# A change to a kernel

A Trainium2 kernel in Tile for eight cores. Each change is traced through the code before it is run; then its result is given, and at the end why.

## The inputs

From the reference program:

~~~python
D_MODEL = 1024
BATCH = 1
SEQ = 1024
DEPTH = 1
DEC_BATCH = 1
DEC_SEQ = 1024
PAST_LEN = 128
GRID_W = 64
N_ATTN_HEADS = 8
ATTN_HEAD_DIM = 64
D_ATTN = N_ATTN_HEADS * ATTN_HEAD_DIM
WIN_ROWS_MAX = 8
WIN_COLS = 16
D_SSD = D_MODEL
SSD_HEAD_DIM = 64
N_SSD_HEADS = D_SSD // SSD_HEAD_DIM
SSD_GROUPS = 2
SSD_HEADS_PER_GROUP = N_SSD_HEADS // SSD_GROUPS
SSD_STATE = 128
SSD_CONV_W = 5
SSD_CHUNK = 128
D_XBC = D_SSD + 2 * SSD_GROUPS * SSD_STATE
DT_MIN = 1e-3
DT_MAX = 1e-1
D_MIX = D_ATTN + D_SSD
D_IN = 3 * D_ATTN + D_SSD + D_XBC + 2 * N_SSD_HEADS
D_FF = 2816
FFN_CONV_W = 3
EPS = 1e-6
kernel_name = 'hybrid_natten_ssd_encoder'
_drawn_inputs = setup_float32
def setup_float32(seed: int = 0) -> dict:
    key = jax.random.key(0)
    ks = jax.random.split(key, 24)
    f32 = jnp.float32
    def nrm(k, shape, scale):
        return jax.random.normal(k, shape, f32) * scale
    def gain(k, shape):
        return 1.0 + 0.05 * jax.random.normal(k, shape, f32)
    dt0 = jnp.exp(jax.random.uniform(ks[12], (DEPTH, 2, N_SSD_HEADS), f32, math.log(DT_MIN), math.log(DT_MAX)))
    return {
        'x_prompt': nrm(ks[0], (BATCH, SEQ, D_MODEL), 1.0),
        'x_sample': nrm(ks[1], (DEC_BATCH, DEC_SEQ, D_MODEL), 1.0),
        'norm_mix_pre': gain(ks[2], (DEPTH, D_MODEL)),
        'norm_mix_post': gain(ks[3], (DEPTH, D_MODEL)),
        'w_in': nrm(ks[4], (DEPTH, D_MODEL, D_IN), D_MODEL ** -0.5),
        'attn_rpb': nrm(ks[5], (DEPTH, N_ATTN_HEADS, 2 * WIN_ROWS_MAX - 1, 2 * WIN_COLS - 1), 0.02),
        'attn_out_norm': gain(ks[6], (DEPTH, D_ATTN)),
        'ssd_conv_w': nrm(ks[7], (DEPTH, SSD_CONV_W, D_XBC), SSD_CONV_W ** -0.5),
        'ssd_conv_b': nrm(ks[8], (DEPTH, D_XBC), 0.02),
        'ssd_dt_bias': dt0 + jnp.log(-jnp.expm1(-dt0)),
        'ssd_a_log': jnp.log(jax.random.uniform(ks[9], (DEPTH, 2, N_SSD_HEADS), f32, 1.0, 16.0)),
        'ssd_d': gain(ks[10], (DEPTH, N_SSD_HEADS)),
        'ssd_norm': gain(ks[11], (DEPTH, D_SSD)),
        'w_out': nrm(ks[13], (DEPTH, D_MIX, D_MODEL), D_MIX ** -0.5),
        'norm_ffn_pre': gain(ks[14], (DEPTH, D_MODEL)),
        'norm_ffn_post': gain(ks[15], (DEPTH, D_MODEL)),
        'w_gate': nrm(ks[16], (DEPTH, D_MODEL, D_FF), D_MODEL ** -0.5),
        'w_up': nrm(ks[17], (DEPTH, D_MODEL, D_FF), D_MODEL ** -0.5),
        'ffn_conv_w': nrm(ks[18], (DEPTH, FFN_CONV_W, D_FF), FFN_CONV_W ** -0.5),
        'ffn_conv_b': nrm(ks[19], (DEPTH, D_FF), 0.02),
        'w_down': nrm(ks[20], (DEPTH, D_FF, D_MODEL), D_FF ** -0.5),
    }
def setup_float32(seed=0):
    import zlib
    import numpy as np
    out = dict(_drawn_inputs(seed))
    spreads = {}
    factors = {'attn_rpb': 6.246, 'ssd_d': 3.333, 'ffn_conv_b': 5.063, 'ssd_conv_b': 3.192}
    for name, (base, spread) in spreads.items():
        noise = np.random.default_rng([zlib.crc32(name.encode()), seed]).standard_normal(out[name].shape)
        drawn = base * np.exp(spread * noise) if base else spread * noise
        out[name] = __import__('jax').numpy.asarray(drawn.astype(out[name].dtype))
    for name, factor in factors.items():
        out[name] = (out[name] * factor).astype(out[name].dtype)
    return out
def setup_inputs():
    return {k: jnp.asarray(v).astype(jnp.bfloat16) for k, v in setup_float32(0).items()}
~~~

## The kernel

This version passes the check below.

~~~python
import numpy as np
import ml_dtypes
import concourse.bass as bass
from concourse import mybir
from concourse.kernels.custom_comms.operand import DstId, remote_transfer
from concourse.kernels.custom_comms.subchip_allgather import plan
from concourse.libnrt import PhysicalAddress
BF = mybir.dt.bfloat16
F32 = mybir.dt.float32
AF = mybir.ActivationFunctionType
ALU = mybir.AluOpType
AX = mybir.AxisListType
SYNC = mybir.DependencyInfo(mybir.DependencyClass.Sync, mybir.DependencyReason.DATA)
NOSYNC = mybir.DependencyInfo(mybir.DependencyClass.NoSync, mybir.DependencyReason.DATA)
EPS = 1e-6
SEQ = 1024
DM = 1024
DFF = 2816
NF = DFF // 128
NEG = -30000.0
C_Q, C_K, C_V, C_DT, C_X, C_Z = 0, 128, 256, 384, 392, 776
NW = 1032
def input_shard_spec():
    return {}
def _const_bf():
    p = np.arange(128)
    q = p % 64
    start = np.clip(q - 8, 0, 48)
    kc = np.arange(64)
    inside = (kc[None, :] >= start[:, None]) & (kc[None, :] < start[:, None] + 16)
    cmask = np.where(inside, 0.0, NEG).astype(np.float32)
    return cmask.astype(ml_dtypes.bfloat16)
def _const_f32():
    p = np.arange(128)
    tu = (p[:, None] <= p[None, :]).astype(np.float32)
    tl = (p[:, None] >= p[None, :]).astype(np.float32)
    ones = np.ones((128, 128), np.float32)
    k = np.arange(128)
    m24 = ((k[:, None] < 24) & (k[:, None] % 8 == np.arange(8)[None, :])).astype(np.float32)
    half = np.full((128, 1), -0.5, np.float32)
    return np.concatenate([tu, tl, ones, m24, half], axis=1)
def _const_rows():
    out = np.zeros((96, 8, 1024), np.float32)
    for k in range(24):
        out[k, k % 8, :] = -1.0
    pair = (np.arange(1024) % 128) // 2
    for i in range(64):
        out[24 + i, 0:4, :] = np.where(pair < i, NEG, 0.0)
        out[24 + i, 4:8, :] = np.where(pair > i, NEG, 0.0)
    return out.astype(ml_dtypes.bfloat16)
def _const_l():
    out = np.zeros((128, 1024), np.float32)
    out[0:24] = 1.0
    pair = (np.arange(1024) % 128) // 2
    for i in range(64):
        out[56 + i] = pair == i
    return out.astype(ml_dtypes.bfloat16)
def _const_edge():
    m = np.ones((8, 4), np.float32)
    m[0, 0] = m[0, 2] = 0.0
    m[7, 1] = m[7, 3] = 0.0
    return m
def kernel(tc, ins, outs):
    nc = tc.nc
    V, S, G, T = nc.vector, nc.scalar, nc.gpsimd, nc.tensor
    groups = [list(range(8))]
    pid = nc.partition_id()
    quarter = pid % 4
    grp = quarter // 2
    par = pid % 2
    cbf_d = nc.inline_tensor(_const_bf(), name="cbf")
    cf_d = nc.inline_tensor(_const_f32(), name="cf32")
    crow_d = nc.inline_tensor(_const_rows(), name="crow")
    lrow_d = nc.inline_tensor(_const_l(), name="lrow")
    cedge_d = nc.inline_tensor(_const_edge(), name="cedge")
    toep_d = nc.dram_tensor("toep", [64, 30 * 127], BF)
    def w2(name):
        return ins[name][0]
    def chain(prev, cur):
        if prev is not None:
            tc.add_manual_dep(cur.ins, prev.ins.name, NOSYNC, reason="bank order")
        return cur
    with (
        tc.tile_pool(name="persist", bufs=1) as pp,
        tc.tile_pool(name="psum", bufs=2, space=bass.MemoryType.PSUM) as psp,
    ):
        def ps(tag, shape, dt=F32):
            return psp.tile(shape, dt, name="ps_" + tag, tag=tag)
        def exchange(dst, src, **how):
            with tc.collective(replica_groups=groups, shared_outs=[dst], sems=1) as cc:
                inc = cc.remote_dma_broadcast_einops(dst, src, remote_sem=cc.sems[0], **how)
                cc.wait_inc(cc.sems[0], inc, acquire=[dst])
        ident = pp.tile([128, 128], BF, name="ident")[:]
        ones = pp.tile([128, 128], BF, name="ones")[:]
        cmask = pp.tile([128, 64], BF, name="cmask")[:]
        cf = pp.tile([128, 393], F32, name="cf_s")
        tu, tl, onesf, m24 = cf[:, 0:128], cf[:, 128:256], cf[:, 256:384], cf[:, 384:392]
        wout = pp.tile([128, 12, 1024], BF, name="wout", tag="wo")
        vecs = pp.tile([128, 64], F32, name="vecs")
        gb = pp.tile([128, 16], BF, name="gb")
        vecf = pp.tile([128, 88], F32, name="vecf")
        gpost = pp.tile([128, 1024], BF, name="gpost")
        xT = pp.tile([128, 8, 2, 130], BF, name="xT")
        RA = pp.tile([128, 8, 130], BF, name="RA")
        RS = pp.tile([128, 8, 260], BF, name="RS")
        MS = pp.tile([128, 8, 2, 130], BF, name="MS")
        sqa = pp.tile([128, 2, 4, 130], BF, name="sqa")
        epst = pp.tile([128, 1], F32, name="epst")
        nhalf = pp.tile([128, 1], F32, name="nhalf")
        V.memset(nhalf[:], -0.5)
        V.memset(epst[:], EPS)
        poolX = tc.tile_pool(name="xbuf", bufs=1, side="right")
        px = poolX.__enter__()
        poolA = tc.tile_pool(name="mixA", bufs=1, side="right")
        pa = poolA.__enter__()
        poolB = tc.tile_pool(name="mixB", bufs=1)
        pb = poolB.__enter__()
        xs_t = px.tile([128, 8, 1024], BF, name="xs_t", tag="xs")
        W = pa.tile([128, 8, NW], BF, name="W")
        hT = pa.tile([128, 8, 1024], BF, name="hT")
        raw = pa.tile([128, 3, 1028], BF, name="raw")
        rows0 = pb.tile([8, 128], BF, name="rows0")
        def vec_rows(name):
            return ins[name][0].rearrange("(r p) -> r p", p=128)
        G.dma_start(out=rows0[:], in_=vec_rows("norm_mix_pre"))
        win = w2("w_in").rearrange("(k p) c -> p k c", p=128)
        G.dma_start(out=W[:, :, 0:128], in_=win[:, :, bass.ds(quarter * 128, 128)])
        G.memset(ident, 1.0)
        G.affine_select(out=ident, in_=ident, pattern=[[1, 128]], compare_op=ALU.is_equal, fill=0.0,
                        base=0, channel_multiplier=-1)
        S.preload_act_table_set("natural_log_exp_and_others")
        V.memset(ones, 1.0)
        def load_w(c0, n, off):
            nc.sync.dma_start(out=W[:, :, c0:c0 + n], in_=win[:, :, off])
        with tc.If(pid < 4) as cmp:
            for t in range(8):
                nc.sync.dma_start(out=xs_t[:, t, :], in_=ins["x_prompt"][0, t * 128:(t + 1) * 128, :])
        with cmp.Else():
            for t in range(8):
                nc.sync.dma_start(out=xs_t[:, t, :], in_=ins["x_sample"][0, t * 128:(t + 1) * 128, :])
        load_w(C_K, 128, bass.ds(quarter * 128 + 512, 128))
        load_w(C_V, 128, bass.ds(quarter * 128 + 1024, 128))
        load_w(C_DT, 4, bass.ds(quarter * 4 + 4096, 4))
        load_w(C_DT + 4, 4, bass.ds(quarter * 4 + 4112, 4))
        dtp_raw = pb.tile([128, 2, 2, 4], BF, name="dtp_raw")
        nc.sync.dma_start(out=dtp_raw[:, 0], in_=w2("ssd_dt_bias")[:, bass.ds(quarter * 4, 4)].partition_broadcast(128))
        nc.sync.dma_start(out=dtp_raw[:, 1], in_=w2("ssd_a_log")[:, bass.ds(quarter * 4, 4)].partition_broadcast(128))
        nc.sync.dma_start(out=cf[:], in_=cf_d[:, :])
        load_w(C_X + 256, 128, bass.ds(grp * 128 + par * 256 + 3584, 128))
        load_w(C_X, 256, bass.ds(quarter * 256 + 2560, 256))
        rows2 = pb.tile([88, 128], BF, name="rows2")
        rpbs = pb.tile([30, 127], BF, name="rpbs")
        V.memset(rpbs[:], 0.0)
        G.dma_start(out=rpbs[:, 48:79], in_=w2("attn_rpb").rearrange("h a b -> (h a) b")[bass.ds(quarter * 30, 30), :])
        G.dma_start(out=cmask, in_=cbf_d[:, :])
        G.dma_start(out=toep_d[:, :].rearrange("q (r c) -> r q c", r=30),
                    in_=rpbs[:].unsqueeze(1).to_broadcast([30, 64, 127]))
        rows1 = pb.tile([64, 128], BF, name="rows1")
        V.memset(rows1[:], 0.0)
        def rowload(dst, r0, n, src):
            G.dma_start(out=dst[r0:r0 + n, :], in_=src)
        cwv, cbv = w2("ssd_conv_w"), ins["ssd_conv_b"][0]
        offs = [quarter * 256, quarter * 256 + 128, grp * 128 + par * 256 + 1024]
        for i, o in enumerate(offs):
            rowload(rows1, 8 + 5 * i, 5, cwv[:, bass.ds(o, 128)])
            rowload(rows1, 28 + i, 1, cbv[bass.ds(o, 128)].unsqueeze(0))
        rowload(rows1, 32, 4, vec_rows("attn_out_norm"))
        rowload(rows1, 36, 8, vec_rows("ssd_norm"))
        rowload(rows1, 44, 8, vec_rows("norm_mix_post"))
        rowload(rows1, 52, 8, vec_rows("norm_ffn_pre"))
        bias = pb.tile([128, 15, 64], BF, name="bias")
        for h in range(2):
            src = bass.AP(toep_d, 63 + h * 15 * 127, [[30 * 127 - 1, 64], [127, 15], [1, 64]])
            G.dma_start(out=bias[64 * h:64 * h + 64, :, :], in_=src)
        load_w(C_Z, 256, bass.ds(quarter * 256 + 1536, 256))
        dsk = pb.tile([128, 2], BF, name="dsk")
        dvec = ins["ssd_d"][0]
        for h in range(2):
            src = dvec[bass.ds(quarter * 4, 4)].rearrange("(a b) -> b a", b=2)[h:h + 1, :]
            nc.sync.dma_start(out=dsk[64 * h:64 * h + 64, :], in_=src.partition_broadcast(64).squeeze(1))
        L = pb.tile([128, 1024], BF, name="L")
        qblk_t = pp.tile([128, 2, 8, 130], BF, name="qblk", tag="sq")
        qblk = qblk_t[:].rearrange("p a b c -> p (a b c)")[:, 0:2048].rearrange("p (r q) -> p r q", r=16)
        xtp = pb.tile([128, 8, 2, 384], BF, name="xtp")
        MA = pb.tile([128, 8, 130], BF, name="MA")
        V.memset(qblk, 0.0)
        for c in range(3):
            G.memset(raw[:, c, 0:2], 0.0)
            G.memset(raw[:, c, 1026:1028], 0.0)
        G.memset(xtp[:], 0.0)
        for t in (MA, MS):
            G.memset(t[:], 0.0)
        xres = pb.tile([128, 2, 1024], BF, name="xres")
        xh = pb.tile([4, 1024], BF, name="xh")
        edge = pb.tile([4, 1], F32, name="edge")
        fcw = w2("ffn_conv_w").rearrange("t (f p) -> t f p", p=128)
        for t in range(3):
            rowload(rows2, 22 * t, 22, fcw[t])
        rowload(rows2, 66, 22, vec_rows("ffn_conv_b"))
        g8 = pb.tile([128, 8], F32, name="g8")
        pg8 = ps("o", [128, 8], BF)
        ss = pb.tile([128, 8], F32, name="ss")
        zs = pb.tile([128, 2, 1024], BF, name="zs")
        rstd = pb.tile([128, 8], F32, name="rstd")
        def scale_w(c0, c1, after=None):
            for k in range(8):
                chain(after, V.tensor_scalar(out=W[:, k, c0:c1], in0=W[:, k, c0:c1], scalar1=g8[:, k:k + 1], scalar2=None, op0=ALU.mult))
        copies, lastt = [], [None]
        def front(t):
            xn = xs_t[:, t, :]
            if t not in (1, 3):
                S.activation(out=zs[:, 0, :], in_=xn, func=AF.Square, accum_out=ss[:, t:t + 1])
            else:
                V.scalar_tensor_tensor(out=zs[:, 1, :], in0=xn, scalar=1.0, in1=xn, op0=ALU.mult, op1=ALU.mult,
                                       accum_out=ss[:, t:t + 1])
            S.activation(out=ss[:, t:t + 1], in_=ss[:, t:t + 1], func=AF.Ln, bias=epst[:], scale=1.0 / DM)
            S.activation(out=rstd[:, t:t + 1], in_=ss[:, t:t + 1], func=AF.Exp, scale=-0.5)
            chain(copies[t - 2] if t >= 2 else None,
                  V.tensor_scalar(out=xn, in0=xn, scalar1=rstd[:, t:t + 1], scalar2=None, op0=ALU.mult))
            pt = ps("tp", [128, 8, 128], BF)
            for k in range(8):
                lastt[0] = T.transpose(out=pt[:, k, :], in_=xn[:, k * 128:(k + 1) * 128], identity=ident)
            copies.append(V.tensor_copy(out=hT[:, :, t * 128:(t + 1) * 128], in_=pt[:]))
            return copies[-1]
        last_mm = [None]
        def proj(c0, half):
            p = ps("pj", [128, 512])
            for k in range(8):
                last_mm[0] = T.matmul(out=p[:], lhsT=W[:, k, c0:c0 + 128], rhs=hT[:, k, half * 512:(half + 1) * 512],
                         start=(k == 0), stop=(k == 7))
            return p
        kT = pb.tile([128, 1024], BF, name="kT")
        VE = pb.tile([128, 8, 128], BF, name="VE")
        VO = pb.tile([128, 7, 128], BF, name="VO")
        dx = pb.tile([128, 8, 8], F32, name="dx")
        dtb = pb.tile([128, 8], F32, name="dtb")
        av = pb.tile([128, 8], F32, name="av")
        def b8(ap, n=8):
            return ap.unsqueeze(1).to_broadcast([128, n, 8])
        def vproj(t0, n):
            p = ps("pj", [128, 3, 136])
            prev = None
            for t in range(n):
                for k in range(8):
                    tok = (t0 + t) * 128
                    prev = chain(prev, T.matmul(out=p[:, t, :], lhsT=hT[:, k, tok:tok + 128],
                                                rhs=W[:, k, C_V:C_V + 136], start=(k == 0), stop=(k == 7)))
            S.activation(out=VE[:, t0:t0 + n, :], in_=p[:, 0:n, 0:128], func=AF.Copy)
            V.tensor_tensor(out=dx[:, t0:t0 + n, :], in0=p[:, 0:n, 128:136], in1=b8(dtb[:], n), op=ALU.add)
            return prev
        def qproj(hf):
            p = proj(C_Q, hf)
            for h in range(2):
                r = slice(64 * h, 64 * h + 64)
                c = S.activation(out=qblk[r, hf * 8:hf * 8 + 8, 64 * h:64 * h + 64],
                                 in_=p[r, :].rearrange("p (r q) -> p r q", q=64), func=AF.Copy, scale=0.125)
            return c
        def kproj(hf):
            p = proj(C_K, hf)
            V.tensor_copy(out=kT[:, hf * 512:(hf + 1) * 512], in_=p[:])
        for t in range(4):
            done = front(t)
        chain(lastt[0], T.transpose(out=pg8[:], in_=rows0[:], identity=ident[0:8, 0:8]))
        chain(done, V.tensor_copy(out=g8[:], in_=pg8[:]))
        scale_w(C_Q, C_K, done)
        qproj(0)
        for t in range(4, 8):
            done = front(t)
        scale_w(C_K, C_V, done)
        qcopy = qproj(1)
        kproj(0)
        scale_w(C_V, C_X, done)
        kproj(1)
        lastq = last_mm[0]
        Rr = px.tile([128, 8, 1024], BF, name="Rr", tag="xs")
        nc.sync.dma_start(out=L[:], in_=lrow_d[:, :])
        nc.sync.dma_start(out=Rr[32:128, :, :], in_=crow_d[:, :, :])
        pv = ps("o", [128, 64], BF)
        chain(lastq, T.transpose(out=pv[:], in_=rows1[:], identity=ident[0:64, 0:64]))
        V.tensor_copy(out=vecs[:], in_=pv[:])
        V.tensor_scalar(out=vecs[:, 8:32], in0=vecs[:, 8:32], scalar1=0.5, scalar2=None, op0=ALU.mult)
        dskf = pb.tile([128, 2], F32, name="dskf")
        chain(done, V.tensor_copy(out=dskf[:], in_=dsk[:]))
        dgD = pb.tile([128, 2, 128], BF, name="dgD")
        for i in range(2):
            V.tensor_scalar(out=dgD[:, i, :], in0=ident, scalar1=dskf[:, i:i + 1], scalar2=None, op0=ALU.mult)
        chain(done, V.tensor_tensor(out=bias[:], in0=bias[:], in1=cmask.unsqueeze(1).to_broadcast([128, 15, 64]), op=ALU.add))
        chain(done, V.tensor_copy(out=dtb[:], in_=dtp_raw[:, 0].rearrange("p a b -> p (a b)")))
        vproj(0, 3)
        vproj(3, 3)
        scale_w(C_X + 256, C_X + 384, done)
        scale_w(C_X, C_X + 256, done)
        scale_w(C_Z, NW, done)
        chain(qcopy, S.activation(out=av[:], in_=dtp_raw[:, 1].rearrange("p a b -> p (a b)"), func=AF.Exp))
        V.tensor_scalar(out=av[:], in0=av[:], scalar1=-1.0, scalar2=None, op0=ALU.mult)
        lastv = vproj(6, 2)
        nc.sync.dma_start(out=VO[0:64, :, :], in_=VE[64:128, 0:7, :])
        nc.sync.dma_start(out=VO[64:128, :, :], in_=VE[0:64, 1:8, :])
        dl = pb.tile([128, 8, 8], F32, name="dl")
        dt = pb.tile([128, 8, 8], F32, name="dt")
        da = pb.tile([128, 8, 8], F32, name="da")
        ldt = pb.tile([128, 8, 8], F32, name="ldt")
        V.tensor_scalar(out=dl[:], in0=dx[:], scalar1=40.0, scalar2=None, op0=ALU.min)
        S.activation(out=dl[:], in_=dl[:], func=AF.Exp)
        S.activation(out=dl[:], in_=dl[:], func=AF.Ln, bias=1.0)
        V.tensor_tensor(out=dt[:], in0=dx[:], in1=dl[:], op=ALU.max)
        V.tensor_scalar(out=ldt[:], in0=dt[:], scalar1=1e-30, scalar2=None, op0=ALU.max)
        S.activation(out=ldt[:], in_=ldt[:], func=AF.Ln)
        V.tensor_tensor(out=da[:], in0=dt[:], in1=b8(av[:]), op=ALU.mult)
        V.tensor_scalar(out=da[:], in0=da[:], scalar1=-70.0, scalar2=None, op0=ALU.max)
        gps = ps("o", [128, 3, 64])
        daf = da[:].rearrange("p c k -> p (c k)")
        prev = None
        for i, m in enumerate((tu, tl, onesf)):
            prev = chain(prev, T.matmul(out=gps[:, i, :], lhsT=m, rhs=daf, start=True, stop=True))
        Gt = pb.tile([128, 8, 8], F32, name="Gt")
        Gs = pb.tile([128, 8, 8], F32, name="Gs")
        tot = pb.tile([128, 8, 8], F32, name="tot")
        gv = gps[:].rearrange("p i (c k) -> p i c k", c=8)
        V.tensor_copy(out=Gt[:, :, 0:4], in_=gv[:, 0, :, 0:4])
        V.tensor_copy(out=Gt[:, :, 4:8], in_=gv[:, 1, :, 4:8])
        V.tensor_copy(out=tot[:], in_=gv[:, 2])
        sp = pb.tile([128, 8, 56], BF, name="sp")
        rem = pb.tile([128, 8, 8], F32, name="rem")
        V.tensor_tensor(out=Gs[:], in0=Gt[:], in1=ldt[:], op=ALU.subtract)
        G.memset(sp[:], 0.0)
        for src, o in ((Gt, 0), (Gs, 32)):
            V.tensor_copy(out=sp[:, :, o:o + 8], in_=src[:])
            V.tensor_tensor(out=rem[:], in0=src[:], in1=sp[:, :, o:o + 8], op=ALU.subtract)
            V.tensor_copy(out=sp[:, :, o + 8:o + 16], in_=rem[:])
            V.tensor_tensor(out=sp[:, :, o + 16:o + 24], in0=rem[:], in1=sp[:, :, o + 8:o + 16], op=ALU.subtract)
        pr = ps("o", [56, 1024], BF)
        for c in range(8):
            T.transpose(out=pr[:, c * 128:(c + 1) * 128], in_=sp[:, c, :], identity=ident)
        arow = pb.tile([32, 1024], BF, name="arow")
        V.tensor_copy(out=arow[:], in_=pr[0:32, :])
        S.activation(out=L[32:56, :], in_=pr[32:56, :], func=AF.Copy)
        for b in range(8):
            V.tensor_scalar(out=Rr[0:32, b, :], in0=arow[:], scalar1=m24[0:32, b:b + 1], scalar2=None, op0=ALU.mult)
        Q2 = pb.tile([128, 8, 8], F32, name="Q2")
        Q3 = pb.tile([128, 8, 8], F32, name="Q3")
        Qt = pb.tile([128, 8, 8], F32, name="Qt")
        V.tensor_tensor(out=Q2[:], in0=tot[:], in1=Gt[:], op=ALU.subtract)
        S.activation(out=Q2[:], in_=Q2[:], func=AF.Exp)
        V.tensor_tensor(out=Q2[:], in0=Q2[:], in1=dt[:], op=ALU.mult)
        S.activation(out=Q3[:], in_=Gt[:], func=AF.Exp)
        S.activation(out=Qt[:], in_=tot[:], func=AF.Exp)
        def attention(r2):
            O = ps("o", [128, 2, 128])
            prev = None
            for rr in range(2):
                r = r2 * 2 + rr
                rs = min(max(r - 4, 0), 8)
                ro = rs - r + 7
                sc = ps("sc", [128, 512])
                T.matmul(out=sc[:], lhsT=ident, rhs=bias[:, ro:ro + 8, :], start=True, stop=False)
                T.matmul(out=sc[:], lhsT=qblk[:, r, :], rhs=kT[:, rs * 64:rs * 64 + 512], start=False, stop=True)
                mx = pb.tile([128, 1], F32, name="mx", bufs=4)
                sm = pb.tile([128, 1], F32, name="sm", bufs=4)
                P = pb.tile([128, 512], BF, name="P", bufs=3)
                V.reduce_max(out=mx[:], in_=sc[:], axis=AX.X, negate=True)
                S.activation(out=P[:], in_=sc[:], func=AF.Exp, bias=mx[:], accum_out=sm[:])
                V.reciprocal(out=sm[:], in_=sm[:])
                V.tensor_scalar(out=P[:], in0=P[:], scalar1=sm[:], scalar2=None, op0=ALU.mult)
                ptp = ps("tp", [128, 4, 128], BF)
                for i in range(4):
                    T.transpose(out=ptp[:, i, :], in_=P[:, i * 128:(i + 1) * 128], identity=ident)
                PT = pb.tile([128, 4, 128], BF, name="PT", bufs=3)
                if rr == 0:
                    V.tensor_copy(out=PT[:], in_=ptp[:])
                else:
                    S.activation(out=PT[:], in_=ptp[:], func=AF.Copy)
                for i in range(4):
                    vt = VE[:, rs // 2 + i, :] if rs % 2 == 0 else VO[:, (rs - 1) // 2 + i, :]
                    prev = chain(prev, T.matmul(out=O[:, rr, :], lhsT=vt, rhs=PT[:, i, :],
                                                start=(i == 0), stop=(i == 3)))
            S.activation(out=MA[0:64, r2, 1:129].rearrange("p (a q) -> p a q", a=2), in_=O[0:64, :, 0:64], func=AF.Copy)
            V.tensor_copy(out=MA[64:128, r2, 1:129].rearrange("p (a q) -> p a q", a=2), in_=O[64:128, :, 64:128])
        xbc = pb.tile([128, 2, 1024], BF, name="xbc")
        own = pa.tile([128, 1024], BF, name="own")
        BC = pb.tile([128, 2, 1024], BF, name="BC")
        convd = [xbc[:, 0, :], xbc[:, 1, :], own[:]]
        tanhs = []
        def conv(c):
            dg = pb.tile([128, 5, 128], BF, name="dg%d" % c)
            for t in range(5):
                (G if c == 1 else V).tensor_scalar(out=dg[:, t, :], in0=ident, scalar1=vecs[:, 8 + 5 * c + t:9 + 5 * c + t],
                                scalar2=None, op0=ALU.mult)
            for hf in range(2):
                p = proj(C_X + 128 * c, hf)
                V.tensor_copy(out=raw[:, c, 2 + hf * 512:2 + (hf + 1) * 512], in_=p[:])
            for hf in range(2):
                p = ps("pj", [128, 512])
                for t in range(5):
                    T.matmul(out=p[:], lhsT=dg[:, t, :], rhs=raw[:, c, hf * 512 + t:hf * 512 + t + 512],
                             start=(t == 0), stop=(t == 4))
                u = pb.tile([128, 512], BF, name="u", bufs=2)
                th = pb.tile([128, 512], BF, name="th", bufs=2)
                S.activation(out=u[:], in_=p[:], func=AF.Identity, bias=vecs[:, 28 + c:29 + c])
                tanhs.append(S.activation(out=th[:], in_=p[:], func=AF.Tanh, bias=vecs[:, 28 + c:29 + c]))
                V.scalar_tensor_tensor(out=convd[c][:, hf * 512:(hf + 1) * 512], in0=th[:], scalar=1.0, in1=u[:],
                                       op0=ALU.add, op1=ALU.mult)
        def zgate(c):
            for hf in range(2):
                p = proj(C_Z + 128 * c, hf)
                th = pb.tile([128, 512], BF, name="th", bufs=2)
                tanhs.append(S.activation(out=th[:], in_=p[:], func=AF.Tanh, scale=0.5))
                V.scalar_tensor_tensor(out=zs[:, c, hf * 512:(hf + 1) * 512], in0=th[:], scalar=1.0, in1=p[:],
                                       op0=ALU.add, op1=ALU.mult)
        def pair_exchange():
            with tc.collective(replica_groups=groups, shared_outs=[BC[:]], sems=2) as cc:
                passed = cc.remote_sem_update_broadcast(cc.sems[1]).ins
                for arm in tc.SwitchCoreId([mybir.EngineType.Pool], n=128):
                    me = plan(2, arm.node_id_4 & 1)[arm.pa.phys]
                    sends = []
                    for w in me.writes:
                        pa_ = PhysicalAddress.from_phys(w.dst)
                        sends.append(remote_transfer(dst_ids=[DstId(rid=pa_.rid, pnc=pa_.pnc)], dma_engine_mask=w.engines,
                                                     remote_sem=cc.sems[0].sem, src=own[:], dst=BC[:, me.rank, :]))
                    cc.remote_dma_fused(sends)
                cc.wait_inc(cc.sems[0], 16, acquire=[BC[:]])
                cc.wait_inc(cc.sems[1], passed.remote_sem_inc(), acquire=[BC[:]])
        btok = pb.tile([128, 8, 128], BF, name="btok")
        xtv = xtp[:].rearrange("p c a (h x) -> p c a h x", h=2)
        def bc(ap):
            return ap.unsqueeze(2).to_broadcast([128, 4, 64])
        def tokmajor(c):
            tk = slice(c * 128, (c + 1) * 128)
            p = ps("tp", [128, 3, 128], BF)
            for i in range(3):
                T.transpose(out=p[:, i, :], in_=(xbc[:, i, tk] if i < 2 else BC[:, 0, tk]), identity=ident)
            V.tensor_copy(out=xtv[:, c, :, :, 0:64], in_=p[:, 0:2, :].rearrange("p a (h e) -> p a h e", h=2))
            return S.activation(out=btok[:, c, :], in_=p[:, 2, :], func=AF.Copy)
        Gms = []
        def fold(k, eng, after):
            if eng is S:
                f = S.activation(out=wout[:, k, :], in_=wout[:, k, :], func=AF.Copy, scale=vecs[:, 32 + k:33 + k])
            else:
                f = eng.tensor_scalar(out=wout[:, k, :], in0=wout[:, k, :], scalar1=vecs[:, 32 + k:33 + k], scalar2=None,
                                      op0=ALU.mult)
            chain(after, f)
        def ssd_e(c):
            tk = slice(c * 128, (c + 1) * 128)
            E = pb.tile([128, 2, 4, 128], BF, name="E", bufs=2)
            for d in range(2):
                p = ps("sc", [128, 4, 128])
                T.matmul(out=p[:], lhsT=L[:, tk], rhs=Rr[:, 4 * d:4 * d + 4, tk], start=True, stop=True)
                S.activation(out=E[:, d], in_=p[:], func=AF.Exp)
                sg = 1 - 2 * d
                lastaff[0] = G.affine_select(out=E[:, d], in_=E[:, d], pattern=[[0, 4], [sg, 128]], compare_op=ALU.is_ge, fill=0.0,
                                base=0, channel_multiplier=-sg)
            Gm = pb.tile([128, 4, 128], BF, name="Gm", bufs=8)
            (G if c < 4 else V).tensor_tensor(out=Gm[:], in0=E[:, 0], in1=E[:, 1], op=ALU.add)
            Gms.append(Gm)
        def ssd_cb(c4):
            p = ps("sc", [128, 4, 128])
            prev = None
            for i in range(4):
                c = c4 * 4 + i
                tk = slice(c * 128, (c + 1) * 128)
                prev = chain(prev, T.matmul(out=p[:, i, :], lhsT=BC[:, 0, tk], rhs=BC[:, 1, tk], start=True, stop=True))
            CB = pb.tile([128, 4, 128], BF, name="CB", bufs=2)
            S.activation(out=CB[:], in_=p[:], func=AF.Copy)
            for i in range(4):
                Gm = Gms[c4 * 4 + i]
                V.tensor_tensor(out=Gm[:], in0=Gm[:], in1=CB[:, i, :].unsqueeze(1).to_broadcast([128, 4, 128]), op=ALU.mult)
        S_in = pb.tile([128, 8, 2, 256], BF, name="S_in")
        G.memset(S_in[:, 0, 0, :], 0.0)
        G.memset(S_in[:, 7, 1, :], 0.0)
        last = [None, None]
        lastxq = [None]
        lastaff = [None]
        def ssd_state(i):
            for d in range(2):
                c = i if d == 0 else 7 - i
                xq = pb.tile([128, 256], BF, name="xq%d" % d, bufs=2)
                lastxq[0] = G.tensor_tensor(out=xq[:].rearrange("p (a h e) -> p a h e", a=2, h=2), in0=xtv[:, c, :, :, 0:64],
                                in1=Q2[:, c, 4 * d:4 * d + 4].rearrange("p (a h) -> p a h", a=2).unsqueeze(3).to_broadcast([128, 2, 2, 64]),
                                op=ALU.mult)
                sp_ = ps("o", [128, 256])
                T.matmul(out=sp_[:], lhsT=btok[:, c, :], rhs=xq[:], start=True, stop=(i == 0))
                if i > 0:
                    dec = pb.tile([128, 256], BF, name="dec%d" % d, bufs=2)
                    V.tensor_tensor(out=dec[:].rearrange("p (h e) -> p h e", h=4), in0=last[d].rearrange("p (h e) -> p h e", h=4),
                                    in1=bc(Qt[:, c, 4 * d:4 * d + 4]), op=ALU.mult)
                    T.matmul(out=sp_[:], lhsT=ident, rhs=dec[:], start=False, stop=True)
                cn = i + 1 if d == 0 else 6 - i
                S.activation(out=S_in[:, cn, d, :], in_=sp_[:], func=AF.Copy)
                last[d] = S_in[:, cn, d, :]
        def ssd_chunk(c, after=None, after2=None):
            tk = slice(c * 128, (c + 1) * 128)
            Gm = Gms[c]
            po = ps("tp", [128, 8, 64])
            T.matmul(out=po[:], lhsT=BC[:, 1, tk], rhs=S_in[:, c].rearrange("p d e -> p (d e)"), start=True, stop=True)
            yo = pb.tile([128, 8, 64], BF, name="yo", bufs=2)
            chain(after, V.tensor_tensor(out=yo[:], in0=po[:], in1=Q3[:, c, :].unsqueeze(2).to_broadcast([128, 8, 64]), op=ALU.mult))
            yp = ps("sc", [128, 2, 128])
            prev = None
            for a in range(2):
                prev = chain(prev, T.matmul(out=yp[:, a, :], lhsT=dgD[:, a, :], rhs=xbc[:, a, tk], start=True, stop=False))
                for h in range(2):
                    prev = chain(prev, T.matmul(out=yp[:, a, :], lhsT=xtp[:, c, a, 128 * h:128 * h + 128], rhs=Gm[:, 2 * a + h, :],
                                                start=False, stop=False))
                for d in range(2):
                    prev = chain(prev, T.matmul(out=yp[:, a, :], lhsT=yo[:, 4 * d + 2 * a:4 * d + 2 * a + 2, :].rearrange("p a b -> p (a b)"),
                                                rhs=ident, start=False, stop=(d == 1)))
            return chain(after2, V.scalar_tensor_tensor(out=MS[:, c, :, 1:129], in0=yp[:], scalar=0.5, in1=zs[:, :, tk],
                                                        op0=ALU.mult, op1=ALU.mult))
        conv(2)
        pair_exchange()
        attention(0)
        ssd_e(0)
        conv(0)
        ssd_e(1)
        ssd_e(2)
        attention(1)
        conv(1)
        ssd_e(3)
        ssd_e(4)
        for i in range(4):
            tokmajor(i)
            bt = tokmajor(7 - i)
        wov = w2("w_out").rearrange("(k p) c -> p k c", p=128)
        vo = nc.sync.dma_start(out=wout[:, 0:4, :], in_=wov[:, 0:4, :])
        tc.add_manual_dep(vo.ins, bt.ins.name, SYNC, reason="queue order")
        for i in range(1, 3):
            vo = chain(vo, nc.sync.dma_start(out=wout[:, 4 * i:4 * i + 4, :], in_=wov[:, 4 * i:4 * i + 4, :]))
        chain(vo, nc.sync.dma_start(out=gpost[:], in_=ins["norm_ffn_post"][0].partition_broadcast(128)))
        chain(vo, nc.sync.dma_start(out=edge[:], in_=cedge_d[bass.ds(pid, 1), :].rearrange("a b -> b a")))
        for s, n in enumerate(("x_prompt", "x_sample")):
            chain(vo, nc.sync.dma_start(out=xres[:, s, :], in_=ins[n][0, bass.ds(pid * 128, 128), :]))
            chain(vo, nc.sync.dma_start(out=xh[2 * s:2 * s + 1, :], in_=ins[n][0, bass.ds((pid * 128 + 1023) % 1024, 1), :]))
            chain(vo, nc.sync.dma_start(out=xh[2 * s + 1:2 * s + 2, :], in_=ins[n][0, bass.ds((pid * 128 + 128) % 1024, 1), :]))
        ssd_state(0)
        attention(2)
        ssd_state(1)
        ssd_e(5)
        ssd_state(2)
        attention(3)
        ssd_state(3)
        ssd_e(6)
        ssd_state(4)
        attention(4)
        ssd_state(5)
        ssd_e(7)
        ssd_state(6)
        attention(5)
        zgate(0)
        ssd_cb(0)
        attention(6)
        ssd_cb(1)
        zgate(1)
        attention(7)
        V.tensor_copy(out=MA[:, 0:7, 129:130], in_=MA[:, 1:8, 1:2])
        mac = V.tensor_copy(out=MA[:, 1:8, 0:1], in_=MA[:, 0:7, 128:129])
        exchange(RA[:], MA[:], rearrange="R P S F -> S P R F")
        pre = S.preload_act_table_set("natural_log_exp_and_others")
        for t in tanhs:
            chain(t, pre)
        for k in range(4):
            fold(k, S, pre)
            fold(k + 8, G, lastaff[0])
        for k in range(4, 8):
            fold(k, S, pre)
        poolA.__exit__(None, None, None)
        poolC = tc.tile_pool(name="wgp", bufs=1, side="right")
        pc = poolC.__enter__()
        wg = pc.tile([128, 8, DFF], BF, name="wg")
        wgv = w2("w_gate").rearrange("(k p) c -> p k c", p=128)
        def load_wg(i0, i1, after=None):
            for i in range(i0, i1):
                sl = slice(i * 352, (i + 1) * 352)
                d = nc.sync.dma_start(out=wg[:, :, sl], in_=wgv[:, :, sl])
                if after is not None:
                    tc.add_manual_dep(d.ins, after.ins.name, SYNC, reason="queue order")
        load_wg(0, 3)
        def rstd_of(p, n, scale):
            w = p.shape[1] if len(p.shape) == 2 else p.shape[1] * p.shape[2]
            r = pp.tile([128, 260], F32, name="rf", bufs=2)
            rb = pp.tile([128, 260], BF, name="rb", bufs=3)
            S.activation(out=r[:, 0:n], in_=p, func=AF.Ln, bias=epst[:], scale=scale)
            last = S.activation(out=rb[:, 0:n], in_=r[:, 0:n], func=AF.Exp, scale=-0.5)
            return rb[:, 0:n], last
        NA = RA[:].rearrange("p (s j) t -> p s j t", s=2)
        def ra_norm():
            sqi = V.tensor_tensor(out=sqa[:].rearrange("p s j t -> p (s j) t"), in0=RA[:], in1=RA[:], op=ALU.mult)
            pst = ps("o", [128, 2, 130])
            prev = None
            for s in range(2):
                for j in range(4):
                    prev = chain(prev, T.matmul(out=pst[:, s, :], lhsT=ones, rhs=sqa[:, s, j, :], start=(j == 0), stop=(j == 3)))
            ra, _ = rstd_of(pst[:].rearrange("p s t -> p (s t)"), 260, 1.0 / 512)
            for s in range(2):
                nai = V.tensor_tensor(out=NA[:, s], in0=RA[:, 4 * s:4 * s + 4, :],
                                in1=ra[:, s * 130:s * 130 + 130].unsqueeze(1).to_broadcast([128, 4, 130]), op=ALU.mult)
            return sqi, nai
        sqi = nai = None
        for c in (3, 4, 2, 5, 1, 6, 0, 7):
            msw = ssd_chunk(c, sqi if c == 0 else None, nai if c == 7 else None)
            if c == 4:
                load_wg(3, 5, msw)
            if c == 6:
                sqi, nai = ra_norm()
        pv2 = ps("o", [128, 88], BF)
        T.transpose(out=pv2[:], in_=rows2[:], identity=ident[0:88, 0:88])
        V.tensor_copy(out=vecf[:], in_=pv2[:])
        V.tensor_copy(out=MS[:, 0:7, :, 129:130], in_=MS[:, 1:8, :, 1:2])
        V.tensor_copy(out=MS[:, 1:8, :, 0:1], in_=MS[:, 0:7, :, 128:129])
        exchange(RS[:], MS[:].rearrange("p s a t -> p s (a t)"), rearrange="R P S F -> S P R F")
        chain(mac, V.tensor_scalar(out=xh[:], in0=xh[:], scalar1=edge[:], scalar2=None, op0=ALU.mult))
        for s in range(2):
            p = ps("tp", [128, 8, 128], BF)
            for k in range(8):
                T.transpose(out=p[:, k, :], in_=xres[:, s, k * 128:(k + 1) * 128], identity=ident)
            xtc = S.activation(out=xT[:, :, s, 1:129], in_=p[:], func=AF.Copy)
        p = ps("tp", [128, 8, 4], BF)
        for k in range(8):
            T.transpose(out=p[:, k, :], in_=xh[:, k * 128:(k + 1) * 128], identity=ident[0:4, 0:4])
        for s in range(2):
            V.tensor_copy(out=xT[:, :, s, 0:130:129], in_=p[:, :, 2 * s:2 * s + 2])
        V.tensor_copy(out=gb[:], in_=vecs[:, 44:60])
        poolB.__exit__(None, None, None)
        poolD = tc.tile_pool(name="ffn", bufs=1)
        pd = poolD.__enter__()
        wu = pd.tile([128, 8, DFF], BF, name="wu")
        wd0 = pd.tile([128, 11, 1024], BF, name="wd0")
        wuv = w2("w_up").rearrange("(k p) c -> p k c", p=128)
        for i in range(8):
            sl = slice(i * 352, (i + 1) * 352)
            if i >= 3:
                load_wg(i + 2, i + 3, xtc) if i < 6 else None
            d = nc.sync.dma_start(out=wu[:, :, sl], in_=wuv[:, :, sl])
            tc.add_manual_dep(d.ins, xtc.ins.name, SYNC, reason="queue order")
        wdv = w2("w_down").rearrange("(f p) c -> p f c", p=128)
        nc.sync.dma_start(out=wd0[:], in_=wdv[:, 0:11, :])
        RSf = RS[:].rearrange("p (s j) (a t) -> p s (j a) t", j=4, a=2)
        NS = RSf
        sqs = pp.tile([128, 2, 8, 130], BF, name="sqs", tag="sq")
        mtag = (("pj", "pj", "o"), ("sc", "sc", "tp"))
        mb = [[ps(mtag[s][b], [128, 3, 130]) for b in range(3)] for s in range(2)]
        mprev = [[None] * 3 for s in range(2)]
        def wo_part(s, k0, terms):
            for m in range(8):
                b = m // 3
                for i, t in enumerate(terms):
                    k = k0 + i
                    mprev[s][b] = chain(mprev[s][b], T.matmul(out=mb[s][b][:, m % 3, :], lhsT=wout[:, k, m * 128:(m + 1) * 128],
                                                              rhs=t, start=(k == 0 and m % 3 == 0),
                                                              stop=(k == 11 and m in (2, 5, 7))))
        wo_part(0, 0, [NA[:, 0, j, :] for j in range(4)])
        V.tensor_tensor(out=sqs[:, 0], in0=RSf[:, 0], in1=RSf[:, 0], op=ALU.mult)
        S.activation(out=sqs[:, 1], in_=RSf[:, 1], func=AF.Square)
        mo = pd.tile([128, 2, 8, 130], BF, name="mo")
        x2 = pd.tile([128, 2, 8, 130], BF, name="x2")
        h2 = pd.tile([128, 8, 2, 130], BF, name="h2")
        sq1 = pp.tile([128, 2, 8, 130], BF, name="sq1", tag="sq")
        lastexp = None
        def ssd_norm(s):
            pst = ps("o", [128, 2, 130])
            prev = mprev[0][2] if s == 0 else None
            for g in range(2):
                for j in range(4):
                    prev = chain(prev, T.matmul(out=pst[:, g, :], lhsT=ones, rhs=sqs[:, s, 4 * g + j, :], start=(j == 0), stop=(j == 3)))
            rg, _ = rstd_of(pst[:].rearrange("p g t -> p (g t)"), 260, 1.0 / 512)
            V.tensor_tensor(out=NS[:, s].rearrange("p (g j) t -> p g j t", g=2), in0=RSf[:, s].rearrange("p (g j) t -> p g j t", g=2),
                            in1=rg.rearrange("p (g t) -> p g t", g=2).unsqueeze(2).to_broadcast([128, 2, 4, 130]), op=ALU.mult)
            return prev
        def evac(s):
            for b in range(3):
                n = min(3, 8 - 3 * b)
                ms = slice(3 * b, 3 * b + n)
                V.tensor_tensor(out=mo[:, s, ms, :], in0=mb[s][b][:, 0:n, :],
                                in1=gb[:, ms].unsqueeze(2).to_broadcast([128, n, 130]), op=ALU.mult)
                S.activation(out=sq1[:, s, ms, :], in_=mb[s][b][:, 0:n, :], func=AF.Square)
        def feat_rstd(src):
            p = ps("o", [128, 130])
            for m in range(8):
                T.matmul(out=p[:], lhsT=ones, rhs=src[:, m, :], start=(m == 0), stop=(m == 7))
            return rstd_of(p[:], 130, 1.0 / DM)
        def resid(s):
            def b8_(ap):
                return ap.unsqueeze(1).to_broadcast([128, 8, 130])
            r1, _ = feat_rstd(sq1[:, s])
            V.tensor_tensor(out=mo[:, s], in0=mo[:, s], in1=b8_(r1), op=ALU.mult)
            V.tensor_tensor(out=x2[:, s], in0=mo[:, s], in1=xT[:, :, s, :], op=ALU.add)
            for k in range(8):
                if k % 2 == 0:
                    V.tensor_scalar(out=mo[:, s, k, :], in0=x2[:, s, k, :], scalar1=vecs[:, 52 + k:53 + k], scalar2=None, op0=ALU.mult)
                else:
                    S.activation(out=mo[:, s, k, :], in_=x2[:, s, k, :], func=AF.Copy, scale=vecs[:, 52 + k:53 + k])
            V.tensor_tensor(out=sq1[:, s, 0:4], in0=x2[:, s, 0:4], in1=x2[:, s, 0:4], op=ALU.mult)
            S.activation(out=sq1[:, s, 4:8], in_=x2[:, s, 4:8], func=AF.Square)
            r2, last = feat_rstd(sq1[:, s])
            V.tensor_tensor(out=h2[:, :, s, :], in0=mo[:, s], in1=b8_(r2), op=ALU.mult)
            return last, r2
        late = px.tile([128, 8192], BF, name="late", tag="xs")
        aT = late[:, 0:NF * 256].rearrange("p (f s t) -> p f s t", f=NF, s=2)
        x2t = late[:, NF * 256:NF * 256 + 2048].rearrange("p (s d) -> p s d", s=2)
        def ffn_mm(f, pg, pu, s):
            cs = slice(f * 128, (f + 1) * 128)
            hg = mo[:, s] if s is not None else h2[:].rearrange("p k s t -> p k (s t)")
            hu = mo[:, s, :, 1:129] if s is not None else h2[:, :, :, 1:129]
            return ([(pg, wg[:, k, cs], hg[:, k], k) for k in range(8)] + [(pu, wu[:, k, cs], hu[:, k], k) for k in range(8)])
        def taps(f, c1, c2, pgv, n):
            S.activation(out=c1, in_=pgv[..., 0:n], func=AF.Identity, scale=vecf[:, f:f + 1], bias=vecf[:, 66 + f:67 + f])
            V.scalar_tensor_tensor(out=c2, in0=pgv[..., 1:n + 1], scalar=vecf[:, 22 + f:23 + f], in1=c1, op0=ALU.mult, op1=ALU.add)
            V.scalar_tensor_tensor(out=c2, in0=pgv[..., 2:n + 2], scalar=vecf[:, 44 + f:45 + f], in1=c2, op0=ALU.mult, op1=ALU.add)
        F0 = 3
        c2s = {}
        def ffn_head(s):
            pg = ps(("pj", "sc")[s], [128, F0, 130])
            pu = ps(("tp", "tp")[s], [128, F0, 128])
            pgp = pup = None
            c1 = pd.tile([128, F0, 128], F32, name="c1h")
            c2 = pd.tile([128, F0, 128], F32, name="c2h", bufs=2)
            pgs = pd.tile([128, F0, 130], F32, name="pgs")
            for f in range(F0):
                for i, (p, w, h, k) in enumerate(ffn_mm(f, pg[:, f, :], pu[:, f, :], s)):
                    mm = T.matmul(out=p, lhsT=w, rhs=h, start=(k == 0), stop=(k == 7))
                    if i < 8:
                        pgp = chain(pgp, mm)
                    else:
                        pup = chain(pup, mm)
            V.tensor_tensor(out=pgs[:], in0=pg[:], in1=r2s[s].unsqueeze(1).to_broadcast([128, F0, 130]), op=ALU.mult)
            for f in range(F0):
                taps(f, c1[:, f, :], c2[:, f, :], pgs[:, f, :], 128)
            c2s[s] = (c2, pu)
        def ffn_head2(s):
            c2, pu = c2s[s]
            ge = pd.tile([128, F0, 128], BF, name="geh")
            chain(lastexp, S.activation(out=ge[:], in_=c2[:], func=AF.Gelu_apprx_tanh))
            V.tensor_tensor(out=ge[:], in0=ge[:], in1=r2s[s][:, 1:129].unsqueeze(1).to_broadcast([128, F0, 128]), op=ALU.mult)
            V.tensor_tensor(out=aT[:, 0:F0, s, :], in0=ge[:], in1=pu[:], op=ALU.mult)
        mprev[1] = [ssd_norm(0)] * 3
        wo_part(1, 0, [NA[:, 1, j, :] for j in range(4)])
        wo_part(0, 4, [NS[:, 0, i, :] for i in range(8)])
        ssd_norm(1)
        evac(0)
        wo_part(1, 4, [NS[:, 1, i, :] for i in range(8)])
        r2s = {}
        _, r2s[0] = resid(0)
        evac(1)
        ffn_head(0)
        lastexp, r2s[1] = resid(1)
        ffn_head2(0)
        ffn_head(1)
        ffn_head2(1)
        wd1 = pp.tile([128, 11, 1024], BF, name="wd1", tag="wo")
        wds = (wd0, wd1)
        nc.sync.dma_start(out=wd1[:], in_=wdv[:, 11:22, :])
        lastg = None
        for f in range(F0, NF):
            pg = ps(("pj", "sc")[f % 2], [128, 2, 130])
            pu = ps(("tp", "o")[f % 2], [128, 2, 128])
            for p, w, h, k in ffn_mm(f, pg[:].rearrange("p s t -> p (s t)"), pu[:], None):
                T.matmul(out=p, lhsT=w, rhs=h, start=(k == 0), stop=(k == 7))
            c1 = pd.tile([128, 2, 128], F32, name="c1", bufs=2)
            c2 = pd.tile([128, 2, 128], F32, name="c2", bufs=2)
            ge = pd.tile([128, 2, 128], BF, name="ge", bufs=2)
            taps(f, c1[:], c2[:], pg[:], 128)
            lastg = S.activation(out=ge[:], in_=c2[:], func=AF.Gelu_apprx_tanh)
            V.tensor_tensor(out=aT[:, f], in0=ge[:], in1=pu[:], op=ALU.mult)
            if f == F0 + 2:
                for s in range(2):
                    p = ps("o", [128, 8, 128], BF)
                    for k in range(8):
                        T.transpose(out=p[:, k, :], in_=x2[:, s, k, 1:129], identity=ident)
                    V.tensor_copy(out=x2t[:, s, :], in_=p[:].rearrange("p a b -> p (a b)"))
        chain(lastg, S.preload_act_table_set("natural_log_exp_and_others"))
        ot = pp.tile([128, 2, 8, 130], BF, name="ot", tag="sq")
        ot = ot[:].rearrange("p a b c -> p (a b c)")[:, 0:2048].rearrange("p (s n d) -> p s n d", s=2, n=2)
        poolC.__exit__(None, None, None)
        poolE = tc.tile_pool(name="outp", bufs=1, side="right")
        pe = poolE.__enter__()
        got = [[pe.tile([128, 8, 512], BF, name="got%d%d" % (s, n)) for n in range(2)] for s in range(2)]
        with tc.collective(replica_groups=groups, shared_outs=[got[s][n][:] for s in range(2) for n in range(2)], sems=4) as cc:
            for s in range(2):
                po = [ps("pj", [128, 512]), ps("sc", [128, 512])]
                acc = pd.tile([128, 2], F32, name="acc", bufs=2)
                rs_ = pd.tile([128, 1], F32, name="rs_", bufs=2)
                for n in range(2):
                    for f in range(NF):
                        T.matmul(out=po[n][:], lhsT=aT[:, f, s, :], rhs=wds[f // 11][:, f % 11, n * 512:(n + 1) * 512],
                                 start=(f == 0), stop=(f == NF - 1))
                    jk = pd.tile([128, 512], BF, name="jk", bufs=1)
                    S.activation(out=jk[:], in_=po[n][:], func=AF.Square, accum_out=acc[:, n:n + 1])
                V.tensor_tensor(out=rs_[:], in0=acc[:, 0:1], in1=acc[:, 1:2], op=ALU.add)
                S.activation(out=rs_[:], in_=rs_[:], func=AF.Ln, bias=epst[:], scale=1.0 / DM)
                S.activation(out=rs_[:], in_=rs_[:], func=AF.Exp, scale=-0.5)
                for n in range(2):
                    cs = slice(n * 512, (n + 1) * 512)
                    fo = pd.tile([128, 512], BF, name="fo", bufs=2)
                    V.scalar_tensor_tensor(out=fo[:], in0=po[n][:], scalar=rs_[:], in1=gpost[:, cs], op0=ALU.mult, op1=ALU.mult)
                    V.tensor_tensor(out=ot[:, s, n, :], in0=fo[:], in1=x2t[:, s, cs], op=ALU.add)
                    inc = cc.remote_dma_broadcast_einops(got[s][n][:], ot[:, s, n, :], remote_sem=cc.sems[2 * s + n], repeat="R P F -> S P R F")
                    cc.wait_inc(cc.sems[2 * s + n], inc, acquire=[got[s][n][:]])
                    nc.sync.dma_start(out=outs[s][0].rearrange("(r p) d -> p r d", p=128)[:, :, cs], in_=got[s][n][:])
        poolE.__exit__(None, None, None)
        poolX.__exit__(None, None, None)
        poolD.__exit__(None, None, None)
~~~

## The check

Each version is built for the chip and then run in the instruction-level simulator with its race detector on. The run must end, and the outputs must be finite and agree with the reference within bounds. A version can fail by a data race, a semaphore race, a deadlock, NaN or inf, wrong values, a read of memory that it has not written, or a refusal by the build. The simulator fills memory that was never written with NaN and refuses most reads of bytes that still belong to an earlier tile. Tile gives a tile its slot at its first write; tiles of one tag take their slots in the order in which the code first writes them, while other ready work may be reordered; a deadlock over slots is found when the kernel is built. The race detector takes semaphore waits and drains, with what follows from them, as order. Queue order serves between TensorE's matmuls and transposes, except in the row-tile case below; on another engine it does not order a compute instruction's write after an earlier compute instruction's read, whatever the distance. It also counts as data races, when nothing orders them, two engines on one PSUM bank and 32-partition quadrant, reads included; two matmuls from different row tiles of one tiling mode into one bank and quadrant; and two Pool instructions in which different Q7 cores both read or both write the same 16 partitions, the cores being counted from each operand's start partition. A wait on an engine's compute instruction covers its earlier compute instructions. Most reads of SBUF or PSUM bytes last written under another tensor's name are refused, padding included.

## Change 1, to the kernel above

~~~diff
--- before.py
+++ after.py
@@ -4,7 +4,7 @@
 from concourse import mybir
 from concourse.kernels.custom_comms.operand import DstId, remote_transfer
 from concourse.kernels.custom_comms.subchip_allgather import plan
-from concourse.libnrt import PhysicalAddress
+from concourse.libnrt import PhysicalAddress, get_dma_mask_from_physical, logical_to_physical_core_id
 BF = mybir.dt.bfloat16
 F32 = mybir.dt.float32
 AF = mybir.ActivationFunctionType
@@ -772,6 +772,16 @@
         poolC.__exit__(None, None, None)
         poolE = tc.tile_pool(name="outp", bufs=1, side="right")
         pe = poolE.__enter__()
+        def to_first(cc, sem, dst, src):
+            for arm in tc.SwitchCoreId([mybir.EngineType.Pool], n=512):
+                rank = arm.logical % 8
+                phys = [logical_to_physical_core_id(arm.logical - rank + r, arm.node_id_4 & 1, trn_type="TRN2") for r in range(8)]
+                masks = [get_dma_mask_from_physical(p_, phys[0]) for p_ in phys]
+                first = PhysicalAddress.from_phys(phys[0])
+                cc.remote_dma(dst[:, rank, :], src, remote_sem=sem, pid=first.pnc, routing_id=first.rid,
+                              dma_engine_mask=masks[rank])
+                if rank == 0:
+                    cc.wait_inc(sem, sum(bin(m_).count("1") for m_ in masks), acquire=[dst[:]])
         got = [[pe.tile([128, 8, 512], BF, name="got%d%d" % (s, n)) for n in range(2)] for s in range(2)]
         with tc.collective(replica_groups=groups, shared_outs=[got[s][n][:] for s in range(2) for n in range(2)], sems=4) as cc:
             for s in range(2):
@@ -792,8 +802,7 @@
                     fo = pd.tile([128, 512], BF, name="fo", bufs=2)
                     V.scalar_tensor_tensor(out=fo[:], in0=po[n][:], scalar=rs_[:], in1=gpost[:, cs], op0=ALU.mult, op1=ALU.mult)
                     V.tensor_tensor(out=ot[:, s, n, :], in0=fo[:], in1=x2t[:, s, cs], op=ALU.add)
-                    inc = cc.remote_dma_broadcast_einops(got[s][n][:], ot[:, s, n, :], remote_sem=cc.sems[2 * s + n], repeat="R P F -> S P R F")
-                    cc.wait_inc(cc.sems[2 * s + n], inc, acquire=[got[s][n][:]])
+                    to_first(cc, cc.sems[2 * s + n], got[s][n], ot[:, s, n, :])
                     nc.sync.dma_start(out=outs[s][0].rearrange("(r p) d -> p r d", p=128)[:, :, cs], in_=got[s][n][:])
         poolE.__exit__(None, None, None)
         poolX.__exit__(None, None, None)
~~~

### Trace

**Step 1. The diff, hunk by hunk.**
- Hunk 1 imports `get_dma_mask_from_physical` and `logical_to_physical_core_id`.
- Hunk 2 adds `to_first`. It is a Pool switch over cores. Each arm sends `src` to `dst[:, rank, :]` on the core `phys[0]`, and one `wait_inc` stands under `if rank == 0:`.
- Hunk 3 removes `remote_dma_broadcast_einops` and the unconditional `cc.wait_inc(..., acquire=[got[s][n][:]])`, and calls `to_first` with `cc.sems[2 * s + n]`, `got[s][n]` and `ot[:, s, n, :]`. The `nc.sync.dma_start` out of `got[s][n]` is unchanged. No PSUM bank, pool tag or shape alters.

**Step 2. The names and shapes of hunks 1 and 2.** `got[s][n]` is `[128, 8, 512]` in BF. `dst[:, rank, :]` is `[128, 512]`, 1024 bytes per partition at byte offset `rank * 1024`. The source `ot[:, s, n, :]` is `[128, 512]` BF, so sizes and dtypes match. `dst` is passed as a tile, and both `dst[:, rank, :]` and `dst[:]` slice it. For rank 0 the offset is 0, for rank 3 it is 3072, for rank 7 it is 7168, and the end is 8192. The bounds hold. The bodies of the two imported functions are not printed, and neither is `remote_dma`; no verdict rests on them here.

**Step 3. Which core each arm targets.** `rank = arm.logical % 8`; `phys` holds the cores `arm.logical - rank + r` for r from 0 to 7. For logical 0 the list is 0..7; for logical 5 rank is 5 and the base is again 0; for logical 7 the base is 0. So all eight arms of one chip name the same `phys[0]`, and eight distinct slots on that core are filled. The last trip, s=1 and n=1, does the same with sem 3 and `got11`.

**Step 4. Does the wait on rank 0 match its increments?** The sends use `masks[rank]`, with `masks[r]` computed from `phys[r]` to `phys[0]`. The wait totals the set bits of all eight masks. If each participating engine posts one increment, the total is exactly the full completion of all eight sends. The Trainium skill's DMA page says that only the full count means that all data landed, and this wait asks for the full sum, not a part. Whether `remote_dma` posts one per mask bit is left out of the print. Each (s, n) uses its own semaphore, 0 to 3, so two gathers cannot fill one another's count. On core 0 nothing points to a failure.

**Step 5. Is `ot` ready before it is sent?** `V.tensor_tensor(out=ot[:, s, n, :], ...)` writes the slice, and the send names that same slice as `src`. Tile orders the Pool read after the Vector write. `ot` is not rewritten for another (s, n), since the slices differ. No write after a read arises from this source.

**Step 6. Who writes `got` on cores 1 to 7?** In the old code every core sent to every core, so all eight slots were filled on each core, and each core waited. Now the list of writers is:
- core 0, `got00`: slots 0..7, from ranks 0..7;
- core 1, `got00`: none, because its own arm targets `phys[0]`, and no other arm targets core 1;
- core 4 and core 7: none likewise.

The same holds for `got01`, `got10` and `got11`. There is no memset or local write of `got` anywhere in the printed kernel.

**Step 7. Who reads `got` on cores 1 to 7?** The line `nc.sync.dma_start(out=outs[s][0].rearrange("(r p) d -> p r d", p=128)[:, :, cs], in_=got[s][n][:])` stands outside the switch and outside any `tc.If`. It runs on every core, four times, and each time reads 8192 bytes per partition of a tile that on seven cores has no writer.

**Step 8. What do those bytes hold?** Could they be the core's own valid data by chance? `poolE` opens with `side="right"` just after `poolC.__exit__`, above the still open `poolX`. Thus `got` takes the place of `wg`. `wg` is 8 * 2816 * 2 = 45056 bytes per partition; the four `got` tiles take 4 * 8192 = 32768, so they lie within it. `wg` was written in full: `load_wg(0, 3)`, `load_wg(3, 5, msw)`, and at i = 3, 4, 5 the slices 5, 6 and 7. The bytes on cores 1 to 7 therefore were last written under the name `wg`. A read of them as `got00` is what the check refuses. Had the space been fresh, it would be NaN instead, which is no better.

**Step 9. Could the declaration of the collective close that?** `shared_outs=[got[s][n][:] ...]` and `acquire=[dst[:]]` declare access for ordering, and the acquire sits only in the arm with rank 0. Neither is printed as moving data into a non-first core's `got`. Even if the build is content with the declaration, the bytes on cores 1 to 7 stay those of `wg`. The finding of step 8 stands, given that each of the eight cores is simulated with its own SBUF.

**Step 10. Remaining places: ordering at the end.** In `pair_exchange` a broadcast on `sems[1]` and its wait show that every core has passed, since its data alone come from one partner. Here a non-first core receives no signal after its send. Could a late ready increment meet a clear on such a core? This is the last collective and its entry and exit signals are not printed, so nothing more can be settled. It would be possible rather than certain.

**Step 11. Is there a hang?** No arm waits for something which is not sent: rank 0 waits for eight sends, and each arm sends before any wait of its own. Ranks 1 to 7 do not wait. No cycle appears in the printed lines.

**Step 12. Weighing.** Core 0 looks sound. On cores 1 to 7 the first output DMA, s=0 and n=0, reads `got00` with no writer, on every schedule; it is certain if the seven cores are simulated. The end-of-collective semaphore question and a possible builder objection to a wait in one arm only are weaker. The forecast is a refused read of another tile's bytes. A pass would require that those cores' output DMAs go unchecked.

Verdict before the run: it reads memory that it has not written, or goes out of bounds (chance of passing: 12 in 100).

### Result

The version read memory that it had not written, or went out of bounds.

~~~text
concourse.bass_interp.WorkerFailure: Worker process crashed during simulation: 3 (exit code 1), 6 (exit code 1), 7 (exit code 1)
Worker 3 raised RuntimeError: Attempt to read data for sbuf tensor got00_2768 (id: 296) accessed memory that's potentially conflicting with
- wg_1578 (line 568, id: 198)
(The other workers' errors are in this exception's `raised`, and on stderr.)
~~~

## Trying a fix

Steps 6 to 8 found this: worker 3 reads `got00_2768`, which nothing wrote there, over `wg_1578`; workers 6 and 7 likely alike. The output DMA needs the restriction that the sends have: only the core with `pid` 0 may read `got`. This covers all four tiles.

~~~diff
--- before.py
+++ after.py
@@ -804,5 +804,6 @@
                     V.tensor_tensor(out=ot[:, s, n, :], in0=fo[:], in1=x2t[:, s, cs], op=ALU.add)
                     to_first(cc, cc.sems[2 * s + n], got[s][n], ot[:, s, n, :])
-                    nc.sync.dma_start(out=outs[s][0].rearrange("(r p) d -> p r d", p=128)[:, :, cs], in_=got[s][n][:])
+                    with tc.If(pid < 1):
+                        nc.sync.dma_start(out=outs[s][0].rearrange("(r p) d -> p r d", p=128)[:, :, cs], in_=got[s][n][:])
         poolE.__exit__(None, None, None)
         poolX.__exit__(None, None, None)
~~~

Cores 1 to 7 then skip every read of `got`. On core 0 the DMA still waits for the full count, since a dependent after the join waits for the largest one. Three risks remain: the check may want outputs from every core, the summed mask bits may differ from what `remote_dma` posts, and an `If` inside the collective may be refused. The change itself aims at the first core alone, so a pass is somewhat more likely. Chance of passing: 66 in 100.

The patched version passed the check.

The run confirms that with the DMA under `with tc.If(pid < 1):` the check passes, and so that it accepts the sends, the summed counts and an `If` inside the collective; the patched version was not run on a chip. The patch cures the fault and keeps the gather. It gives up the output writes of cores 1 to 7, which had no gathered data. That workers 6 and 7 failed alike was a guess, marked likely.

## Why change 1 failed

The deciding rule is in the check's text: most reads of bytes last written under another tensor's name are refused. Before the change, `remote_dma_broadcast_einops` with `repeat=` filled every core's `got`, and that push protected the unconditional output `nc.sync.dma_start`.

The wait does not help on cores 1 to 7: the join only pads their count up to rank 0's total, and brings no data.

A chip has no such refusal: seven cores would store gate weights into `outs` (not run). That is wrong data, harmful wherever those cores' outputs, or a buffer shared with them, are used.

The trace in hindsight. Step 6 decided it by listing the writers of `got` per core, and step 8 named `wg` correctly; 45056, 32768 and the slices 5, 6 and 7 recount.

One step is partly false. Step 11: "Ranks 1 to 7 do not wait" and "rank 0 waits for eight sends". `cc.wait_inc` executes nothing in any arm; it only declares, and on every core the output DMA after the join waits for the largest total, padded on cores 1 to 7. The conclusion of no hang holds.

Steps 2 and 4 left open what the unprinted bodies of `remote_dma` and the imported functions do. The patched version has the same sends and counts, so its pass settles for the simulator those doubts and step 10's about the collective's end. It also shows that the check passes without output DMAs on cores 1 to 7.

To carry over. When a broadcast becomes a gather to one core, list the writers of the destination on each other core, and check that every later read of it runs only on the core that receives, or takes only bytes last written under the destination's own name on the reading core.
